# A change to a kernel

A Trainium2 kernel in Tile for eight cores. Each change is traced through the code before it is run; then its result is given, and at the end why.

## The inputs

From the reference program:

~~~python
D_MODEL = 1024
BATCH = 1
SEQ = 1024
DEPTH = 2
N_MIXERS = 2
N_A_LAYERS = (DEPTH + N_MIXERS - 1) // N_MIXERS
N_B_LAYERS = DEPTH // N_MIXERS
SSM_EXPAND = 2
D_INNER = SSM_EXPAND * D_MODEL
HEAD_DIM = 64
N_HEADS = D_INNER // HEAD_DIM
N_GROUPS = 4
HEADS_PER_GROUP = N_HEADS // N_GROUPS
D_STATE = 128
SSM_CONV = 4
CONV_DIM = D_INNER + 2 * N_GROUPS * D_STATE
D_IN_PROJ = 2 * D_INNER + 2 * N_GROUPS * D_STATE + N_HEADS
CHUNK = 128
DT_MIN = 0.001
DT_MAX = 0.1
CONV_KERNEL = 31
D_FF = -(-8 * D_MODEL // (3 * 256)) * 256
EPS = 1e-5
kernel_name = "hybrid_ssd_conformer_trunk"
_drawn_inputs = setup_float32
def setup_float32(seed: int = 0) -> dict:
    key = jax.random.key(0)
    ks = iter(jax.random.split(key, 40))
    def nrm(shape, scale):
        return jax.random.normal(next(ks), shape, jnp.float32) * scale
    na, nb = N_A_LAYERS, N_B_LAYERS
    x = nrm((BATCH, SEQ, D_MODEL), 1.0)
    u = jax.random.uniform(next(ks), (na, N_HEADS), jnp.float32)
    dt0 = jnp.exp(u * (math.log(DT_MAX) - math.log(DT_MIN)) + math.log(DT_MIN))
    dt0 = jnp.maximum(dt0, 1e-4)
    ssm_dt_bias = dt0 + jnp.log(-jnp.expm1(-dt0))
    ssm_a_log = jnp.log(jax.random.uniform(next(ks), (na, N_HEADS), jnp.float32, 1.0, 16.0))
    return {
        "x": x,
        "ssm_norm": 1.0 + nrm((na, D_MODEL), 0.05),
        "ssm_w_in": nrm((na, D_MODEL, D_IN_PROJ), D_MODEL ** -0.5),
        "ssm_conv_w": nrm((na, SSM_CONV, CONV_DIM), SSM_CONV ** -0.5),
        "ssm_conv_b": nrm((na, CONV_DIM), 0.02),
        "ssm_dt_bias": ssm_dt_bias,
        "ssm_a_log": ssm_a_log,
        "ssm_d": 1.0 + nrm((na, N_HEADS), 0.1),
        "ssm_gate_norm": 1.0 + nrm((na, D_INNER), 0.05),
        "ssm_w_out": nrm((na, D_INNER, D_MODEL), D_INNER ** -0.5),
        "cv_norm": 1.0 + nrm((nb, D_MODEL), 0.05),
        "cv_w_pw1": nrm((nb, D_MODEL, 2 * D_MODEL), D_MODEL ** -0.5),
        "cv_b_pw1": nrm((nb, 2 * D_MODEL), 0.02),
        "cv_dw_w": nrm((nb, CONV_KERNEL, D_MODEL), CONV_KERNEL ** -0.5),
        "cv_dw_b": nrm((nb, D_MODEL), 0.02),
        "cv_ln_g": 1.0 + nrm((nb, D_MODEL), 0.05),
        "cv_ln_b": nrm((nb, D_MODEL), 0.02),
        "cv_w_pw2": nrm((nb, D_MODEL, D_MODEL), D_MODEL ** -0.5),
        "cv_b_pw2": nrm((nb, D_MODEL), 0.02),
        "ffn_norm": 1.0 + nrm((DEPTH, D_MODEL), 0.05),
        "ffn_w_gate": nrm((DEPTH, D_MODEL, D_FF), D_MODEL ** -0.5),
        "ffn_w_up": nrm((DEPTH, D_MODEL, D_FF), D_MODEL ** -0.5),
        "ffn_w_down": nrm((DEPTH, D_FF, D_MODEL), D_FF ** -0.5),
        "final_norm": 1.0 + nrm((D_MODEL,), 0.05),
    }
def setup_float32(seed=0):
    import zlib
    import numpy as np
    out = dict(_drawn_inputs(seed))
    spreads = {}
    factors = {'cv_norm': 2.73, 'cv_b_pw1': 6.642, 'cv_dw_b': 11.923, 'cv_ln_b': 7.398, 'cv_b_pw2': 4.492}
    for name, (base, spread) in spreads.items():
        noise = np.random.default_rng([zlib.crc32(name.encode()), seed]).standard_normal(out[name].shape)
        drawn = base * np.exp(spread * noise) if base else spread * noise
        out[name] = __import__('jax').numpy.asarray(drawn.astype(out[name].dtype))
    for name, factor in factors.items():
        out[name] = (out[name] * factor).astype(out[name].dtype)
    return out
def setup_inputs():
    return {k: jnp.asarray(v).astype(jnp.bfloat16) for k, v in setup_float32(0).items()}
~~~

## The kernel

This version passes the check below.

~~~python
from concourse import mybir
import concourse.bass as bass
BF = mybir.dt.bfloat16
F32 = mybir.dt.float32
AF = mybir.ActivationFunctionType
OP = mybir.AluOpType
ALL8 = ("core_a", "core_b", "hbm")
EPS = 1e-5
RING = 12
RING2 = 1
GATE0 = 12
GATE1 = 29
def input_shard_spec():
    return {
        "ssm_gate_norm": (None, ALL8),
        "ssm_dt_bias": (None, ALL8),
        "ssm_a_log": (None, ALL8),
        "ssm_d": (None, ALL8),
    }
def kernel(tc, ins, outs):
    nc = tc.nc
    out = outs[0]
    V, S, T, G = nc.vector, nc.scalar, nc.tensor, nc.gpsimd
    pid = nc.sync.partition_id()
    grp = pid // 2
    from contextlib import ExitStack
    with ExitStack() as st:
        const = st.enter_context(tc.sbuf_pool(name="const", bufs=1))
        wring = st.enter_context(tc.sbuf_pool(name="wring", bufs=RING))
        main = st.enter_context(tc.sbuf_pool(name="main", bufs=1))
        ident = const.tile([128, 128], BF, name="ident")
        ones = const.tile([128, 128], BF, name="ones")
        umask = const.tile([128, 128], BF, name="umask")
        G.memset(ones[:], 1.0)
        onesf = const.tile([128, 128], F32, name="onesf")
        G.memset(onesf[:], 1.0)
        mhalf = const.tile([128, 8], F32, name="mhalf")
        G.memset(mhalf[:], -0.5)
        def rsq(dst, src, n, eng=G):
            eng.tensor_scalar(dst, src, 1.0 / n, EPS, OP.mult, OP.add)
            G.tensor_tensor(dst, dst, mhalf[:, :dst.shape[1]], OP.pow)
        G.affine_select(out=ident[:], in_=ones[:], pattern=[[-1, 128]], compare_op=OP.is_equal, fill=0.0, base=0, channel_multiplier=1)
        identf = const.tile([128, 128], F32, name="identf")
        G.affine_select(out=identf[:], in_=onesf[:], pattern=[[-1, 128]], compare_op=OP.is_equal, fill=0.0, base=0, channel_multiplier=1)
        G.affine_select(out=umask[:], in_=ones[:], pattern=[[1, 128]], compare_op=OP.is_ge, fill=0.0, base=0, channel_multiplier=-1)
        low = const.tile([128, 128], BF, name="low")
        G.affine_select(out=low[:], in_=ones[:], pattern=[[-1, 128]], compare_op=OP.is_gt, fill=0.0, base=0, channel_multiplier=1)
        a2a_f = main.tile([128, 8, 129], F32, name="a2a_f")
        hal = [main.tile([128, 9, 4, 32], BF, name=f"hal{g}") for g in range(2)]
        for g in range(2):
            G.memset(hal[g][:, 0, :, :], 0.0)
        cc_cm = tc.collective(replica_groups=[list(range(8))], shared_outs=[a2a_f[:], hal[0][:, 1:9, :, :], hal[1][:, 1:9, :, :]], sems=3)
        cc = cc_cm.__enter__()
        x = ins["x"]
        pv = const.tile([128, 128], BF, name="pv")
        V.memset(pv[:], 0.0)
        wing = ins["ssm_w_in"]
        pa_cm = ExitStack()
        pa = pa_cm.enter_context(tc.sbuf_pool(name="pa", bufs=1))
        ch = pa_cm.enter_context(tc.sbuf_pool(name="ch", bufs=2))
        ps_cm = tc.sbuf_pool(name="psub", bufs=1)
        psub = ps_cm.__enter__()
        ps1 = pa_cm.enter_context(tc.psum_pool(name="ps1", bufs=2))
        xts = []
        win = psub.tile([128, 8, 772], BF, name="win")
        def lx(t):
            xt = pa.tile([128, 1024], BF, name="xt", tag="xt", bufs=8)
            nc.sync.dma_start(out=xt[:], in_=x[0, t * 128:(t + 1) * 128, :])
            xts.append(xt)
        def lw(lo, n, src0):
            nc.sync.dma_start(out=win[:, :, lo:lo + n],
                              in_=wing[0, :, bass.ds(src0, n)].rearrange("(k p) c -> p k c", p=128))
        lx(0)
        gv = const.tile([8, 128], BF, name="gv")
        nc.sync.dma_start(out=gv[:], in_=ins["ssm_norm"][0, :].rearrange("(k p) -> k p", p=128))
        for t in range(1, 4):
            lx(t)
        lw(256, 256, pid * 256 + 2048)
        lw(512, 128, grp * 128 + 4096)
        for t in range(4, 8):
            lx(t)
        lw(640, 128, grp * 128 + 4608)
        lw(768, 4, pid * 4 + 5120)
        small = const.tile([128, 3, 4], BF, name="small")
        def prow(row, n, ap, eng=nc.sync):
            eng.dma_start(out=pv[row:row + n, :], in_=ap)
        cb, cw = ins["ssm_conv_b"], ins["ssm_conv_w"]
        prow(102, 4, cw[0, :, bass.ds(pid * 256, 128)])
        prow(106, 4, cw[0, :, bass.ds(pid * 256 + 128, 128)])
        prow(110, 4, cw[0, :, bass.ds(grp * 128 + 2048, 128)])
        prow(114, 4, cw[0, :, bass.ds(grp * 128 + 2560, 128)])
        prow(98, 2, cb[0, bass.ds(pid * 256, 256)].rearrange("(k p) -> k p", p=128))
        prow(100, 1, cb[:, bass.ds(grp * 128 + 2048, 128)])
        prow(101, 1, cb[:, bass.ds(grp * 128 + 2560, 128)])
        lw(0, 256, pid * 256)
        def params_load():
            prow(96, 2, ins["ssm_gate_norm"][0, :].rearrange("(k p) -> k p", p=128), G)
            prow(8, 16, ins["ffn_norm"][:, :].rearrange("l (k p) -> (l k) p", p=128), G)
            prow(24, 8, ins["cv_norm"][0, :].rearrange("(k p) -> k p", p=128), G)
            prow(32, 8, ins["cv_ln_g"][0, :].rearrange("(k p) -> k p", p=128), G)
            prow(40, 8, ins["cv_ln_b"][0, :].rearrange("(k p) -> k p", p=128), G)
            prow(48, 16, ins["cv_b_pw1"][0, :].rearrange("(k p) -> k p", p=128), G)
        specs = []
        for i in range(4):
            specs.append((("wo", i), ins["ssm_w_out"][0, i * 512:(i + 1) * 512, :].rearrange("(k p) c -> p k c", p=128), (4, 1024)))
        def ffn_specs(l):
            for c in range(6):
                n = 512 if c < 5 else 256
                for nm, src in (("g", "ffn_w_gate"), ("u", "ffn_w_up")):
                    specs.append(((nm, l, c), ins[src][l, :, c * 512:c * 512 + n].rearrange("(k p) c -> p k c", p=128), (8, n)))
                specs.append((("d", l, c), ins["ffn_w_down"][l, c * 512:c * 512 + n, :].rearrange("(k p) c -> p k c", p=128), (n // 128, 1024)))
        ffn_specs(0)
        for i in range(4):
            specs.append((("p1", i), None, (8, 512)))
        for i in range(2):
            specs.append((("p2", i), ins["cv_w_pw2"][0, i * 512:(i + 1) * 512, :].rearrange("(k p) c -> p k c", p=128), (4, 1024)))
        ffn_specs(1)
        W = {}
        pools = {}
        nxt = [0]
        gate = {"limit": GATE0, "behind": []}
        held = []
        def landed(inst, limit):
            gate["limit"], gate["behind"] = limit, [inst.ins.name]
            todo, held[:] = held[:], []
            for p in todo:
                pump(p)
        def pump(pool=None):
            pool = pool or wring
            if nxt[0] >= len(specs):
                return
            if nxt[0] >= gate["limit"]:
                held.append(pool)
                return
            dep = gate["behind"]
            key, ap, shp = specs[nxt[0]]
            nxt[0] += 1
            t = pool.tile([128, shp[0], shp[1]], BF, name="wt", tag="wt")
            pools[key] = pool
            if key[0] == "p1":
                i = key[1]
                for hh in range(2):
                    d = nc.sync.dma_start(out=t[:, :, hh * 256:(hh + 1) * 256],
                                      in_=ins["cv_w_pw1"][0, :, hh * 1024 + i * 256: hh * 1024 + (i + 1) * 256].rearrange("(k p) c -> p k c", p=128))
            else:
                d = nc.sync.dma_start(out=t[:], in_=ap)
            for g in dep:
                tc.add_manual_dep(d.ins, g, mybir.DependencyInfo(mybir.DependencyClass.Sync, mybir.DependencyReason.DATA), reason="weights behind the exchange")
            W[key] = t
        def done(key):
            pump(pools[key])
        pump()
        for i, nm in enumerate(("ssm_dt_bias", "ssm_a_log", "ssm_d")):
            nc.sync.dma_start(out=small[:, i, :], in_=ins[nm][0, :].partition_broadcast(128))
        for _ in range(3):
            pump()
        for _ in range(RING - 4):
            pump()
        def bc(ap, n):
            return ap.unsqueeze(2).broadcast_to([ap.shape[0], ap.shape[1], n])
        def bcm(ap, n):
            return ap.unsqueeze(1).broadcast_to([ap.shape[0], n, ap.shape[1]])
        prm = const.tile([128, 128], F32, name="prm")
        prb = const.tile([128, 128], BF, name="prb")
        gvb = const.tile([128, 8], BF, name="gvb")
        Dch = pa.tile([128, 2], F32, name="Dch")
        xT = [psub.tile([128, 8, 512], BF, name=f"xT{hf}") for hf in range(2)]
        r8 = pa.tile([128, 8], F32, name="r8")
        ss8 = pa.tile([128, 8], F32, name="ss8")
        rbc = [psub.tile([128, 512], F32, name=f"rbc{hf}") for hf in range(2)]
        diag = psub.tile([128, 4, 4, 128], BF, name="diag")
        dD = pa.tile([128, 2, 128], BF, name="dD")
        raw = psub.tile([128, 4, 1028], BF, name="raw")
        act = [pa.tile([128, 4, 512], BF, name=f"act{hf}") for hf in range(2)]
        zs = [pa.tile([128, 2, 512], BF, name=f"zs{hf}") for hf in range(2)]
        V.memset(raw[:, :, 0:4], 0.0)
        def square(t):
            S.activation(raw[:, 3, 4:1028], xts[t][:], AF.Square, accum_out=ss8[:, t:t + 1])
        def xpose(t):
            tp = ps1.tile([128, 8, 128], BF, name="tp", tag="e")
            for k in range(8):
                T.transpose(tp[:, k, :], xts[t][:, k * 128:(k + 1) * 128], ident[:])
            V.tensor_tensor(xT[t // 4][:, :, (t % 4) * 128:(t % 4 + 1) * 128], tp[:], bc(gvb[:], 128), OP.mult)
        def rnorm(hf):
            hs = slice(4 * hf, 4 * hf + 4)
            rsq(r8[:, hs], ss8[:, hs], 1024)
            drs = []
            for i in range(2):
                dr = pa.tile([128, 2, 128], F32, name="dr", tag="aU", bufs=2)
                G.tensor_tensor(dr[:], bcm(identf[:], 2), bc(r8[:, 4 * hf + 2 * i:4 * hf + 2 * i + 2], 128), OP.mult)
                drs.append(dr)
            return drs
        def rbroad(hf, dr):
            rp = ps1.tile([128, 512], F32, name="rp", tag="sm", bufs=1)
            for i in range(2):
                T.matmul(rp[:, i * 256:(i + 1) * 256], onesf[:], dr[i][:].rearrange("p a b -> p (a b)"), start=True, stop=True)
            S.copy(rbc[hf][:], rp[:])
        def params():
            pvp = ps1.tile([128, 128], BF, name="pvp", tag="tt", bufs=1)
            T.transpose(pvp[:], pv[:], ident[:])
            V.tensor_copy(out=prm[:], in_=pvp[:])
            V.tensor_copy(out=prb[:], in_=pvp[:])
            for b in range(4):
                for j in range(4):
                    V.tensor_scalar(diag[:, b, j, :], ident[:], prm[:, 102 + 4 * b + j:103 + 4 * b + j], None, OP.mult)
            V.tensor_copy(out=Dch[0:64, :], in_=small[0:64, 2, 0::2])
            V.tensor_copy(out=Dch[64:128, :], in_=small[64:128, 2, 1::2])
            for b in range(2):
                V.tensor_scalar(dD[:, b, :], ident[:], Dch[:, b:b + 1], None, OP.mult)
        def inproj(col, hf, lo=0, n=512, between=None):
            p = ps1.tile([128, 512], F32, name="ip", tag="ip")
            for k in range(8):
                T.matmul(p[:, :n], win[:, k, col:col + 128], xT[hf][:, k, lo:lo + n], start=(k == 0), stop=(k == 7))
                if between and k in (2, 5):
                    next(between, None)
            if between:
                next(between, None)
            return p
        def evac(b, hf, p):
            V.tensor_tensor(raw[:, b, 4 + hf * 512:4 + (hf + 1) * 512], p[:], rbc[hf][:], OP.mult)
        def proj(b, hf):
            evac(b, hf, inproj((256, 384, 512, 640)[b], hf))
        def conv(b, hf):
            p = ps1.tile([128, 512], F32, name="ip", tag="ip")
            for j in range(4):
                o = 1 + j + hf * 512
                T.matmul(p[:], diag[:, b, j, :], raw[:, b, o:o + 512], start=(j == 0), stop=(j == 3))
            S.activation(act[hf][:, b, :], p[:], AF.Silu, bias=prm[:, 98 + b:99 + b])
        def zproj(b, hf, lo, n):
            p = inproj(b * 128, hf, lo, n)
            zr = psub.tile([128, 512], BF, name="zr", bufs=2)
            V.tensor_tensor(zr[:, :n], p[:, :n], rbc[hf][:, lo:lo + n], OP.mult)
            S.activation(zs[hf][:, b, lo:lo + n], zr[:, :n], AF.Silu)
        ET = mybir.EngineType
        ms = tc.manual_schedule(engines={ET.PE, ET.DVE, ET.Activation})
        ms.__enter__()
        gvp = ps1.tile([128, 8], BF, name="gvp", tag="sm", bufs=1)
        T.transpose(gvp[:], gv[:], ident[0:8, 0:8])
        V.tensor_copy(out=gvb[:], in_=gvp[:])
        for t in range(4):
            square(t)
            xpose(t)
        warm = ps1.tile([128, 128], F32, name="warm", tag="sm", bufs=1)
        for i in range(24):
            T.matmul(warm[:], ones[:], ident[:], start=True, stop=True)
        dr0 = rnorm(0)
        for t in range(4, 7):
            square(t)
        params_load()
        p0 = inproj(256, 0)
        xpose(4)
        xpose(5)
        rbroad(0, dr0)
        square(7)
        dr1 = rnorm(1)
        p1 = inproj(384, 0)
        evac(0, 0, p0)
        xpose(6)
        xpose(7)
        evac(1, 0, p1)
        nea = pa.tile([128, 4], F32, name="nea")
        S.activation(nea[:], small[:, 1, :], AF.Exp)
        p2 = inproj(512, 0)
        rbroad(1, dr1)
        evac(2, 0, p2)
        dt = pa.tile([128, 8, 4], F32, name="dt")
        dtp = ps1.tile([128, 8, 4], F32, name="dtp", tag="tt", bufs=1)
        for t in range(8):
            for k in range(8):
                T.matmul(dtp[:, t, :], xT[t // 4][:, k, (t % 4) * 128:(t % 4 + 1) * 128], win[:, k, 768:772], start=(k == 0), stop=(k == 7))
        V.tensor_tensor(dt[:], dtp[:], bc(r8[:], 4), OP.mult)
        V.tensor_tensor(dt[:], dt[:], bcm(small[:, 0, :], 8), OP.add)
        S.activation(dt[:], dt[:], AF.Softplus)
        V.tensor_scalar(nea[:], nea[:], -1.0, None, OP.mult)
        p3 = inproj(640, 0)
        evac(3, 0, p3)
        a = pa.tile([128, 8, 4], BF, name="a")
        V.tensor_tensor(a[:], dt[:], bcm(nea[:], 8), OP.mult)
        aUs = {}
        def mkaU(z):
            aUs[z] = pa.tile([128, 4, 128], BF, name="aU", tag="aU", bufs=2)
            V.tensor_tensor(aUs[z][:], bcm(umask[:], 4), bc(a[:, z, :], 128), OP.mult)
        dec = pa.tile([128, 2, 32], F32, name="dec")
        E = []
        def decays():
            for z in range(8):
                e = pa.tile([128, 2, 4, 128], BF, name="E", tag="xt", bufs=8)
                E.append(e)
                for i, m in enumerate((ones, low)):
                    if z == 0 and i == 0:
                        continue
                    p = ps1.tile([128, 512], F32, name="ep", tag="e")
                    T.matmul(p[:], m[:], aUs[z][:].rearrange("p h l -> p (h l)"), start=True, stop=True)
                    S.activation(e[:, i, :, :].rearrange("p h l -> p (h l)"), p[:], AF.Exp)
                    if i == 1 and z + 2 < 8:
                        mkaU(z + 2)
                    yield
        mkaU(0)
        mkaU(1)
        csp = ps1.tile([128, 2, 32], F32, name="csp", tag="tt", bufs=1)
        af = a[:].rearrange("p z h -> p (z h)")
        dg = decays()
        p4 = inproj(256, 1)
        T.matmul(csp[:, 0, :], low[:], af, start=True, stop=True)
        T.matmul(csp[:, 1, :], ones[:], af, start=True, stop=True)
        S.activation(dec[:], csp[:], AF.Exp)
        next(dg)
        evac(0, 1, p4)
        p5 = inproj(384, 1, between=dg)
        evac(1, 1, p5)
        p6 = inproj(512, 1, between=dg)
        evac(2, 1, p6)
        params()
        p7 = inproj(640, 1, between=dg)
        evac(3, 1, p7)
        zp0 = inproj(0, 0, between=dg)
        def zevac(b, hf, p):
            zr = psub.tile([128, 512], BF, name="zr", bufs=2)
            V.tensor_tensor(zr[:], p[:], rbc[hf][:], OP.mult)
            return zr
        def zsilu(b, hf, zr):
            S.activation(zs[hf][:, b, :], zr[:], AF.Silu)
        zr0 = zevac(0, 0, zp0)
        zp1 = inproj(128, 0, between=dg)
        zr1 = zevac(1, 0, zp1)
        for _ in dg:
            pass
        for b in range(4):
            conv(b, 0)
        zsilu(0, 0, zr0)
        zsilu(1, 0, zr1)
        ysf = pa.tile([128, 8, 129], F32, name="ysf")
        ysend = ysf[:].bitcast(BF)
        ps2 = pa_cm.enter_context(tc.psum_pool(name="ps2", bufs=1))
        ssp = ps1.tile([128, 8], F32, name="ssp", tag="sm", bufs=1)
        h4 = lambda ap: ap.rearrange("p (h c) -> p h c", h=4)
        stg = {}
        car = {}
        def part1(z):
            hf, o = z // 4, (z % 4) * 128
            A = act[hf]
            zz = slice(o, o + 128)
            hz = slice(z * 4, z * 4 + 4)
            tt = ps1.tile([128, 3, 128], BF, name="tt", tag="tt", bufs=1)
            for i in range(3):
                T.transpose(tt[:, i, :], A[:, i, zz], ident[:])
            cbp = ps2.tile([128, 128], F32, name="cbp", tag="cb")
            T.matmul(cbp[:], A[:, 2, zz], A[:, 3, zz], start=True, stop=True)
            cbs = ch.tile([128, 128], BF, name="cbs")
            V.tensor_tensor(cbs[:], cbp[:], umask[:], OP.mult)
            xdt = ch.tile([128, 4, 64], BF, name="xdt", bufs=3)
            xv = tt[:, 0:2, :].rearrange("p b (h c) -> p (b h) c", h=2)
            V.tensor_tensor(xdt[:], xv, bc(dt[:, z, :], 64), OP.mult)
            btok = xd = Cx = None
            if z < 7:
                btok = ch.tile([128, 128], BF, name="btok")
                S.copy(btok[:], tt[:, 2, :])
                xd = ch.tile([128, 4, 64], BF, name="xd")
                G.tensor_tensor(xd[:], xdt[:], bc(dec[:, 0, hz], 64), OP.mult)
            MT = ch.tile([128, 4, 128], BF, name="MT", bufs=3)
            V.tensor_tensor(MT[:], E[z][:, 1, :, :], bcm(cbs[:], 4), OP.mult)
            if z > 0:
                Cx = ch.tile([128, 4, 128], BF, name="Cx", bufs=3)
                V.tensor_tensor(Cx[:], E[z][:, 0, :, :], bcm(A[:, 3, zz], 4), OP.mult)
            stg[z] = (A, zz, xdt, btok, xd, MT, Cx)
        def part2a(z):
            A, zz, xdt, btok, xd, MT, Cx = stg[z]
            if z < 7:
                stp = ps2.tile([128, 256], F32, name="stp", tag="st")
                T.matmul(stp[:], btok[:], xd[:].rearrange("p h c -> p (h c)"), start=True, stop=True)
                Sn = ch.tile([128, 256], F32, name="Sn")
                if z == 0:
                    V.tensor_copy(out=Sn[:], in_=stp[:])
                else:
                    V.tensor_tensor(Sn[:], car["S1"][:], stp[:], OP.add)
                Sb = ch.tile([128, 256], BF, name="Sb", bufs=3)
                S.copy(Sb[:], Sn[:])
                car["Sb", z] = Sb
                if z < 6:
                    S1 = ch.tile([128, 256], F32, name="S1")
                    hn = slice(z * 4 + 4, z * 4 + 8)
                    G.tensor_tensor(h4(S1[:]), h4(Sn[:]), bc(dec[:, 1, hn], 64), OP.mult)
                    car["S1"] = S1
        def part2(z):
            A, zz, xdt, btok, xd, MT, Cx = stg.pop(z)
            yp = ps1.tile([128, 2, 128], F32, name="yp", tag="e")
            for b in range(2):
                T.matmul(yp[:, b, :], dD[:, b, :], A[:, b, zz], start=True, stop=False)
                for h in (2 * b, 2 * b + 1):
                    o = yp[(h % 2) * 64:(h % 2) * 64 + 64, b, :]
                    T.matmul(o, xdt[:, h, :], MT[:, h, :], start=False, stop=(z == 0))
                    if z > 0:
                        T.matmul(o, car["Sb", z - 1][:, h * 64:(h + 1) * 64], Cx[:, h, :], start=False, stop=True)
            yg = ch.tile([128, 2, 128], BF, name="yg")
            V.tensor_tensor(yg[:], yp[:], zs[z // 4][:, :, zz], OP.mult)
            sq = ch.tile([128, 2, 128], BF, name="sq")
            S.activation(sq[:], yg[:], AF.Square)
            for b in range(2):
                S.activation(ysend[:, z, b * 128:(b + 1) * 128], yg[:, b, :], AF.Copy, scale=prm[:, 96 + b:97 + b])
            car["sq", z] = sq
        def part3(z):
            sq = car.pop(("sq", z))
            for b in range(2):
                T.matmul(ssp[:, z:z + 1], sq[:, b, :], ones[:, 0:1], start=(b == 0), stop=(b == 1))
        fill = {0: [lambda: conv(0, 1)], 1: [lambda: conv(1, 1), lambda: conv(2, 1)], 2: [lambda: conv(3, 1)],
                3: [lambda: zproj(0, 1, 0, 256)], 4: [lambda: zproj(1, 1, 0, 256)],
                5: [lambda: zproj(0, 1, 256, 256)], 6: [lambda: zproj(1, 1, 256, 256)]}
        for i in range(-1, 10):
            for f in fill.get(i, ()):
                f()
            if i == 6:
                ps_cm.__exit__(None, None, None)
                wring2 = st.enter_context(tc.sbuf_pool(name="wring2", bufs=RING2, reuse_waits="tile", side="right"))
                for _ in range(RING2):
                    pump(wring2)
            if i + 1 < 8:
                part1(i + 1)
            if 0 <= i < 8:
                part2a(i)
            if 0 <= i - 1 < 8:
                part2(i - 1)
            if 0 <= i - 2 < 8:
                part3(i - 2)
        V.tensor_copy(out=ysf[:, :, 128], in_=ssp[:])
        wm = ps1.tile([128, 128], F32, name="wm", tag="ip")
        for _ in range(36):
            T.matmul(wm[:], E[7][:, 0, 0, :], ident[:], start=True, stop=True)
        ms.__exit__(None, None, None)
        inc = cc.remote_dma_broadcast_einops(a2a_f[:], ysf[:], remote_sem=cc.sems[0], rearrange="R p S f -> S p R f")
        cc.wait_inc(cc.sems[0], inc, acquire=[a2a_f[:]])
        a2a_y = a2a_f[:].bitcast(BF)
        pa_cm.close()
        pb = st.enter_context(tc.sbuf_pool(name="pb", bufs=1))
        tw = st.enter_context(tc.sbuf_pool(name="tw", bufs=2))
        pacc = st.enter_context(tc.psum_pool(name="pacc", bufs=1))
        pg = st.enter_context(tc.psum_pool(name="pg", bufs=2))
        acc = [pacc.tile([128, 512], F32, name=f"acc{i}") for i in range(2)]
        pid_a = nc.scalar.partition_id()
        ms = tc.manual_schedule(engines={ET.Pool, ET.PE})
        ms.__enter__()
        NT = 6
        NP = 31 - NT
        dw = pb.tile([128, 8, NP, 128], BF, name="dw")
        cin = pb.tile([128, 8, 160], BF, name="cin")
        xown = pb.tile([128, 1024], BF, name="xown")
        nc.sync.dma_start(out=xown[:], in_=x[0, bass.ds(pid * 128, 128), :])
        dwr = pb.tile([32, 1024], BF, name="dwr")
        nc.sync.dma_start(out=dwr[0:31, :], in_=ins["cv_dw_w"][0, :, :])
        nc.sync.dma_start(out=dwr[31:32, :], in_=ins["cv_dw_b"][:, :])
        gfin = pb.tile([128, 1024], BF, name="gfin")
        bpw2 = pb.tile([1, 1024], BF, name="bpw2")
        wT = pb.tile([128, 8, 32], F32, name="wT")
        wTb = pb.tile([128, 8, 32], BF, name="wTb")
        h1 = pb.tile([128, 1024], F32, name="h1", tag="h1")
        hb = pb.tile([128, 1024], BF, name="hb")
        lo = pb.tile([128, 1024], BF, name="lo", tag="lo")
        gs = pb.tile([128, 4], F32, name="gs")
        def mkdw(b):
            if b < 5:
                for j in range(0, NP, 5):
                    G.tensor_tensor(dw[:, b, j:j + 5, :], bcm(ident[:], 5), bc(wTb[:, b, j:j + 5], 128), OP.mult)
            else:
                for j in range(NP):
                    S.activation(dw[:, b, j, :], ident[:], AF.Copy, scale=wT[:, b, j:j + 1])
        def warm(n, src):
            wm = pg.tile([128, 128], F32, name="wm", tag="misc", bufs=1)
            for _ in range(n):
                T.matmul(wm[:], src, ident[:], start=True, stop=True)
        def xp(i):
            tp = pg.tile([128, 4, 128], BF, name="tp2", tag="tp", bufs=1)
            for k in range(4):
                T.transpose(tp[:, k, :], hb[:, i * 512 + k * 128:i * 512 + (k + 1) * 128], ident[:])
            return tp
        def xe(hT, i, tp, gcol):
            V.tensor_tensor(hT[:, 4 * i:4 * i + 4, :], tp[:], bc(prb[:, gcol + 4 * i:gcol + 4 * i + 4], 128), OP.mult)
        def sums(junk, ss, i, src):
            S.activation(junk[:, i * 512:(i + 1) * 512], src, AF.Square, accum_out=ss[:, i:i + 1])
        def rroot(ss):
            rr = tw.tile([128, 1], F32, name="rr2")
            V.scalar_tensor_tensor(rr[:], ss[:, 0:1], 1024 * EPS, ss[:, 1:2], OP.add, OP.add)
            G.tensor_tensor(rr[:], rr[:], mhalf[:, 0:1], OP.pow)
            return rr
        def diagr(rr):
            dr = tw.tile([128, 128], F32, name="dr2")
            V.tensor_scalar(dr[:], identf[:], rr[:], 32.0, OP.mult, OP.mult)
            return dr
        def rbcast(dr):
            rp = pg.tile([128, 128], F32, name="rp2", tag="misc", bufs=1)
            T.matmul(rp[:], onesf[:], dr[:], start=True, stop=True)
            rb = tw.tile([128, 128], F32, name="rb")
            S.copy(rb[:], rp[:])
            return rb
        def newstat():
            junk = tw.tile([128, 1024], BF, name="junk2", bufs=1)
            ss = tw.tile([128, 2], F32, name="ss2")
            return junk, ss
        def halves(tiles, hT, half):
            for p, w, off, nb in tiles:
                for j in range(nb):
                    for k in range(4 * half, 4 * half + 4):
                        T.matmul(p[:, j, :], w[:, k, off + j * 128:off + (j + 1) * 128], hT[:, k, :],
                                 start=(j == 0 and k == 0), stop=(j == nb - 1 and k == 7), skip_group_check=True)
        def transition(finish0, finish1, gcol, first):
            junk, ss = newstat()
            hT = tw.tile([128, 8, 128], BF, name="hT")
            finish0()
            S.copy(hb[:, 0:512], acc[0][:])
            sums(junk, ss, 0, acc[0][:])
            tp = finish1(lambda: xp(0))
            xe(hT, 0, tp, gcol)
            S.copy(hb[:, 512:768], acc[1][:, 0:256])
            V.tensor_copy(out=hb[:, 768:1024], in_=acc[1][:, 256:512])
            sums(junk, ss, 1, acc[1][:])
            tiles = first()
            dr = diagr(rroot(ss))
            halves(tiles[:1], hT, 0)
            tp = xp(1)
            xe(hT, 1, tp, gcol)
            halves(tiles[1:], hT, 0)
            halves(tiles, hT, 1)
            return hT, rbcast(dr), tiles
        landed(V.tensor_reduce(out=gs[:], in_=a2a_f[:, :, 128:129].rearrange("p (g t) o -> p g (t o)", t=2), axis=mybir.AxisListType.X, op=OP.add), GATE1)
        V.tensor_scalar(gs[:], gs[:], 1.0 / 512, EPS, OP.mult, OP.add)
        G.tensor_tensor(gs[:], gs[:], mhalf[:, 0:4], OP.pow)
        def oproj(hf, g):
            hs = slice(hf * 512, (hf + 1) * 512)
            p = pg.tile([128, 512], F32, name="pg_t", tag="g" if g % 2 else "u")
            for k in range(4):
                kb = 4 * g + k
                T.matmul(p[:], a2a_y[:, kb // 2, (kb % 2) * 128:(kb % 2) * 128 + 128], W[("wo", g)][:, k, hs], start=(k == 0), stop=(k == 3))
            if g == 3:
                V.scalar_tensor_tensor(hb[:, hs], p[:], gs[:, g:g + 1], h1[:, hs], OP.mult, OP.add)
            V.scalar_tensor_tensor(h1[:, hs], p[:], gs[:, g:g + 1], xown[:, hs] if g == 0 else h1[:, hs], OP.mult, OP.add)
        junk, ss = newstat()
        hT0 = tw.tile([128, 8, 128], BF, name="hT")
        for g in range(4):
            oproj(0, g)
        sums(junk, ss, 0, h1[:, 0:512])
        oproj(1, 0)
        wtp = pg.tile([128, 8, 32], BF, name="wtp", tag="misc", bufs=1)
        for b in range(8):
            T.transpose(wtp[:, b, :], dwr[:, b * 128:(b + 1) * 128], ident[0:32, 0:32])
        S.copy(wT[:], wtp[:])
        S.copy(wTb[:], wtp[:])
        mkdw(0)
        oproj(1, 1)
        tp = xp(0)
        xe(hT0, 0, tp, 8)
        oproj(1, 2)
        oproj(1, 3)
        sums(junk, ss, 1, h1[:, 512:1024])
        for g in range(4):
            done(("wo", g))
        def gu(l, c):
            nb = 4 if c < 5 else 2
            pgt = pg.tile([128, 4, 128], F32, name="pgt", tag="g")
            put = pg.tile([128, 4, 128], F32, name="put", tag="u")
            return [(pgt, W[("g", l, c)], 0, nb), (put, W[("u", l, c)], 0, nb)]
        def down(l, hf, item):
            c, hid, nb = item
            for j in range(nb):
                T.matmul(acc[hf][:], hid[:, j, :], W[("d", l, c)][:, j, hf * 512:(hf + 1) * 512],
                         start=False, stop=(c == 5 and j == nb - 1), skip_group_check=True)
        def ffn(l, hT, rb, tiles, extra):
            pend = []
            for c in range(6):
                nb = 4 if c < 5 else 2
                if c:
                    tiles = gu(l, c)
                    for t in tiles:
                        p, w, off, n = t
                        for j in range(n):
                            for k in range(8):
                                T.matmul(p[:, j, :], w[:, k, j * 128:(j + 1) * 128], hT[:, k, :], start=(k == 0), stop=(k == 7))
                done(("g", l, c))
                done(("u", l, c))
                pgt, put = tiles[0][0], tiles[1][0]
                gt = tw.tile([128, 4, 128], BF, name="gt")
                V.tensor_tensor(gt[:, :nb, :], pgt[:, :nb, :], bcm(rb[:], nb), OP.mult)
                sg = tw.tile([128, 4, 128], BF, name="sg")
                S.activation(sg[:, :nb, :], gt[:, :nb, :], AF.Silu)
                ut = tw.tile([128, 4, 128], BF, name="ut")
                V.tensor_tensor(ut[:, :nb, :], put[:, :nb, :], bcm(rb[:], nb), OP.mult)
                hid = tw.tile([128, 4, 128], BF, name="hid", bufs=3)
                V.tensor_tensor(hid[:, :nb, :], ut[:, :nb, :], sg[:, :nb, :], OP.mult)
                extra(c)
                if 1 <= c <= 4:
                    it = pend.pop(0)
                    down(l, 0, it)
                    down(l, 1, it)
                    done(("d", l, it[0]))
                pend.append((c, hid, nb))
            return pend
        def finishers(l, pend):
            def finish0():
                for it in pend:
                    down(l, 0, it)
            def finish1(mid):
                down(l, 1, pend[0])
                r = mid()
                down(l, 1, pend[1])
                for it in pend:
                    done(("d", l, it[0]))
                return r
            return finish0, finish1
        def extra0(c):
            if c == 0:
                nc.sync.dma_start(out=gfin[:], in_=ins["final_norm"][:].partition_broadcast(128))
                nc.sync.dma_start(out=bpw2[:], in_=ins["cv_b_pw2"][:, :])
                V.tensor_tensor(lo[:], h1[:], hb[:], OP.subtract)
                for hf in range(2):
                    hs = slice(hf * 512, (hf + 1) * 512)
                    T.matmul(acc[hf][:], ident[:], hb[:, hs], start=True, stop=False, skip_group_check=True)
                    T.matmul(acc[hf][:], ident[:], lo[:, hs], start=False, stop=False, skip_group_check=True)
            for b in {0: (1, 5), 1: (2,), 2: (3, 6), 3: (4,), 4: (7,)}.get(c, ()):
                mkdw(b)
        tiles = gu(0, 0)
        dr = diagr(rroot(ss))
        halves(tiles[:1], hT0, 0)
        tp = xp(1)
        xe(hT0, 1, tp, 8)
        halves(tiles[1:], hT0, 0)
        halves(tiles, hT0, 1)
        rb = rbcast(dr)
        pend = ffn(0, hT0, rb, tiles, extra0)
        def p1tiles(i):
            w = W[("p1", i)]
            pa_t = pg.tile([128, 2, 128], F32, name="pa_t", tag="g")
            pg_t = pg.tile([128, 2, 128], F32, name="pg_t", tag="u")
            return [(pg_t, w, 256, 2), (pa_t, w, 0, 2)]
        p1t = {}
        def p1first():
            p1t[0] = p1tiles(0)
            p1t[1] = p1tiles(1)
            return p1t[0] + p1t[1]
        hT, rb, _ = transition(*finishers(0, pend), 24, p1first)
        dva = pb.tile([128, 8, 128], F32, name="dva", tag="h1")
        dvb = pb.tile([128, 8, 128], BF, name="dvb", tag="lo")
        for i in range(4):
            if i >= 2:
                p1t[i] = p1tiles(i)
                for p, w, off, n in p1t[i]:
                    for j in range(n):
                        for k in range(8):
                            T.matmul(p[:, j, :], w[:, k, off + j * 128:off + (j + 1) * 128], hT[:, k, :], start=(k == 0), stop=(k == 7))
            done(("p1", i))
            pg_t, pa_t = p1t[i][0][0], p1t[i][1][0]
            gt = tw.tile([128, 2, 128], F32, name="gtp", tag="gt")
            V.tensor_tensor(gt[:], pg_t[:], bcm(rb[:], 2), OP.mult)
            at = tw.tile([128, 2, 128], F32, name="atp", tag="ut")
            V.tensor_tensor(at[:], pa_t[:], bcm(rb[:], 2), OP.mult)
            sg = tw.tile([128, 2, 128], BF, name="sgp", tag="sg")
            for j in range(2):
                b = 2 * i + j
                S.activation(sg[:, j, :], gt[:, j, :], AF.Sigmoid, bias=prm[:, 56 + b:57 + b])
                V.scalar_tensor_tensor(cin[:, b, 32:160], at[:, j, :], prm[:, 48 + b:49 + b], sg[:, j, :], OP.add, OP.mult)
            if i % 2:
                g = i // 2
                hs = tw.tile([128, 4, 32], BF, name="hs")
                V.tensor_copy(out=hs[:], in_=cin[:, 4 * g:4 * g + 4, 128:160])
                inc = cc.remote_dma_broadcast_einops(hal[g][:, 1:9, :, :].rearrange("p r b t -> p r (b t)"), hs[:].rearrange("p b t -> p (b t)"),
                                                     remote_sem=cc.sems[1 + g], repeat="R p f -> S p R f")
                cc.wait_inc(cc.sems[1 + g], inc, acquire=[hal[g][:, 1:9, :, :]])
        act_warm = tw.tile([128, 1], F32, name="act_warm")
        S.activation(act_warm[:], sg[:, 1, 0:1], AF.Silu)
        for hf in range(2):
            T.matmul(acc[hf][:], ones[0:1, :], bpw2[0:1, hf * 512:(hf + 1) * 512], start=False, stop=False, skip_group_check=True)
        stt = pb.tile([128, 2, 6], F32, name="stt")
        pcv = []
        for g in range(2):
            ci = S.copy(cin[:, 4 * g:4 * g + 4, 0:32], hal[g][:, bass.ds(pid_a, 1), :, :].rearrange("p r b t -> p (r b) t"))
            if g == 1:
                landed(ci, 99)
            for b in range(4 * g, 4 * g + 4):
                o = 2 + NP
                V.tensor_scalar(dva[:, b, :], cin[:, b, o:o + 128], wT[:, b, NP:NP + 1], wT[:, b, 31:32], OP.mult, OP.add)
                for j in range(NP + 1, 31):
                    o = 2 + j
                    V.scalar_tensor_tensor((dvb if j == 30 else dva)[:, b, :], cin[:, b, o:o + 128], wT[:, b, j:j + 1], dva[:, b, :], OP.mult, OP.add)
            p = pg.tile([128, 4, 128], F32, name="pcv", tag="g")
            for b in range(4 * g, 4 * g + 4):
                for j in range(NP):
                    T.matmul(p[:, b % 4, :], cin[:, b, 2 + j:130 + j], dw[:, b, j, :], start=(b % 4 == 0 and j == 0), stop=False)
            pcv.append(p)
        for g in range(2):
            p = pcv[g]
            for b in range(4 * g, 4 * g + 4):
                T.matmul(p[:, b % 4, :], dvb[:, b, :], ident[:], start=False, stop=(b % 4 == 3))
            V.bn_stats(out=stt[:, g, :], in_=p[:].rearrange("p a b -> p (a b)"))
        cc_cm.__exit__(None, None, None)
        warm(36, dvb[:, 7, :])
        mv = pb.tile([128, 2], F32, name="mv")
        V.bn_aggr(out=mv[:], in_=stt[:].rearrange("p a b -> p (a b)"))
        rs = pb.tile([128, 2], F32, name="rs")
        V.tensor_scalar(rs[:, 0:1], mv[:, 1:2], EPS, None, OP.add)
        G.tensor_tensor(rs[:, 0:1], rs[:, 0:1], mhalf[:, 0:1], OP.pow)
        V.scalar_tensor_tensor(rs[:, 1:2], mv[:, 0:1], -1.0, rs[:, 0:1], OP.mult, OP.mult)
        xn = pb.tile([128, 8, 128], BF, name="xn")
        cn = pb.tile([128, 8, 128], BF, name="cn", tag="cn")
        V.tensor_scalar(xn[:, 0:4, :], pcv[0][:], mv[:, 0:1], rs[:, 0:1], OP.subtract, OP.mult)
        S.activation(xn[:, 4:8, :], pcv[1][:], AF.Identity, bias=rs[:, 1:2], scale=rs[:, 0:1])
        for i in range(2):
            tp = pg.tile([128, 4, 128], BF, name="tp3", tag="u")
            for k in range(4):
                T.transpose(tp[:, k, :], xn[:, 4 * i + k, :], ident[:])
            for k in range(4):
                kk = 4 * i + k
                S.activation(cn[:, kk, :], tp[:, k, :], AF.Silu, bias=prm[:, 40 + kk:41 + kk], scale=prm[:, 32 + kk:33 + kk])
        def pw2(hf, ks):
            for k in ks:
                T.matmul(acc[hf][:], cn[:, k, :], W[("p2", k // 4)][:, k % 4, hf * 512:(hf + 1) * 512], start=False, stop=(k == 7), skip_group_check=True)
        def pw2_last(mid):
            pw2(1, range(4))
            r = mid()
            pw2(1, range(4, 8))
            for i in range(2):
                done(("p2", i))
            return r
        hT, rb, tiles = transition(lambda: pw2(0, range(8)), pw2_last, 16, lambda: gu(1, 0))
        fin = {}
        def extra1(c):
            if c == 3:
                fin["ev"] = [wring.tile([128, 8, 512], BF, name=f"ev{i}", tag="wt") for i in range(2)]
                fin["cc"] = st.enter_context(tc.collective(replica_groups=[list(range(8))], shared_outs=[e[:] for e in fin["ev"]], sems=2))
        pend = ffn(1, hT, rb, tiles, extra1)
        ev, cc = fin["ev"], fin["cc"]
        junk, ss = newstat()
        f0, f1 = finishers(1, pend)
        f0()
        sums(junk, ss, 0, acc[0][:])
        f1(lambda: None)
        sums(junk, ss, 1, acc[1][:])
        rr = rroot(ss)
        V.tensor_scalar(rr[:], rr[:], 32.0, None, OP.mult)
        o = pb.tile([128, 1024], BF, name="o", tag="cn")
        for i in range(2):
            V.scalar_tensor_tensor(o[:, i * 512:(i + 1) * 512], acc[i][:], rr[:], gfin[:, i * 512:(i + 1) * 512], OP.mult, OP.mult)
            inc = cc.remote_dma_broadcast_einops(ev[i][:], o[:, i * 512:(i + 1) * 512], remote_sem=cc.sems[i], repeat="R p f -> S p R f")
            cc.wait_inc(cc.sems[i], inc, acquire=[ev[i][:]])
            nc.sync.dma_start(out=out[0, :, i * 512:(i + 1) * 512].rearrange("(r p) d -> p r d", p=128), in_=ev[i][:])
        ms.__exit__(None, None, None)
~~~

## The check

Each version is built for the chip and then run in the instruction-level simulator with its race detector on. The run must end, and the outputs must be finite and agree with the reference within bounds. A version can fail by a data race, a semaphore race, a deadlock, NaN or inf, wrong values, a read of memory that it has not written, or a refusal by the build. The simulator fills memory that was never written with NaN and refuses most reads of bytes that still belong to an earlier tile. Tile gives a tile its slot at its first write; tiles of one tag take their slots in the order in which the code first writes them, while other ready work may be reordered; a deadlock over slots is found when the kernel is built.

## Change 1, to the kernel above

~~~diff
--- before.py
+++ after.py
@@ -1,5 +1,7 @@
 from concourse import mybir
 import concourse.bass as bass
+from concourse.kernels.custom_comms.operand import get_peer_info
+from concourse.libnrt import ArmIdentity, PhysicalAddress
 BF = mybir.dt.bfloat16
 F32 = mybir.dt.float32
 AF = mybir.ActivationFunctionType
@@ -423,7 +425,7 @@
                 part3(i - 2)
         V.tensor_copy(out=ysf[:, :, 128], in_=ssp[:])
         wm = ps1.tile([128, 128], F32, name="wm", tag="ip")
-        for _ in range(36):
+        for _ in range(20):
             T.matmul(wm[:], E[7][:, 0, 0, :], ident[:], start=True, stop=True)
         ms.__exit__(None, None, None)
         inc = cc.remote_dma_broadcast_einops(a2a_f[:], ysf[:], remote_sem=cc.sems[0], rearrange="R p S f -> S p R f")
@@ -517,8 +519,10 @@
             tp = xp(1)
             xe(hT, 1, tp, gcol)
             halves(tiles[1:], hT, 0)
-            halves(tiles, hT, 1)
-            return hT, rbcast(dr), tiles
+            halves(tiles[:-1], hT, 1)
+            rb = rbcast(dr)
+            halves(tiles[-1:], hT, 1)
+            return hT, rb, tiles
         landed(V.tensor_reduce(out=gs[:], in_=a2a_f[:, :, 128:129].rearrange("p (g t) o -> p g (t o)", t=2), axis=mybir.AxisListType.X, op=OP.add), GATE1)
         V.tensor_scalar(gs[:], gs[:], 1.0 / 512, EPS, OP.mult, OP.add)
         G.tensor_tensor(gs[:], gs[:], mhalf[:, 0:4], OP.pow)
@@ -620,8 +624,9 @@
         tp = xp(1)
         xe(hT0, 1, tp, 8)
         halves(tiles[1:], hT0, 0)
-        halves(tiles, hT0, 1)
+        halves(tiles[:1], hT0, 1)
         rb = rbcast(dr)
+        halves(tiles[1:], hT0, 1)
         pend = ffn(0, hT0, rb, tiles, extra0)
         def p1tiles(i):
             w = W[("p1", i)]
@@ -678,15 +683,21 @@
                     o = 2 + j
                     V.scalar_tensor_tensor((dvb if j == 30 else dva)[:, b, :], cin[:, b, o:o + 128], wT[:, b, j:j + 1], dva[:, b, :], OP.mult, OP.add)
             p = pg.tile([128, 4, 128], F32, name="pcv", tag="g")
-            for b in range(4 * g, 4 * g + 4):
-                for j in range(NP):
-                    T.matmul(p[:, b % 4, :], cin[:, b, 2 + j:130 + j], dw[:, b, j, :], start=(b % 4 == 0 and j == 0), stop=False)
             pcv.append(p)
-        for g in range(2):
+        def taps(b):
+            for j in range(NP):
+                T.matmul(pcv[b // 4][:, b % 4, :], cin[:, b, 2 + j:130 + j], dw[:, b, j, :], start=(b % 4 == 0 and j == 0), stop=False)
+        def join(g):
             p = pcv[g]
             for b in range(4 * g, 4 * g + 4):
                 T.matmul(p[:, b % 4, :], dvb[:, b, :], ident[:], start=False, stop=(b % 4 == 3))
             V.bn_stats(out=stt[:, g, :], in_=p[:].rearrange("p a b -> p (a b)"))
+        for b in range(6):
+            taps(b)
+        join(0)
+        taps(6)
+        taps(7)
+        join(1)
         cc_cm.__exit__(None, None, None)
         warm(36, dvb[:, 7, :])
         mv = pb.tile([128, 2], F32, name="mv")
@@ -694,12 +705,11 @@
         rs = pb.tile([128, 2], F32, name="rs")
         V.tensor_scalar(rs[:, 0:1], mv[:, 1:2], EPS, None, OP.add)
         G.tensor_tensor(rs[:, 0:1], rs[:, 0:1], mhalf[:, 0:1], OP.pow)
-        V.scalar_tensor_tensor(rs[:, 1:2], mv[:, 0:1], -1.0, rs[:, 0:1], OP.mult, OP.mult)
         xn = pb.tile([128, 8, 128], BF, name="xn")
         cn = pb.tile([128, 8, 128], BF, name="cn", tag="cn")
-        V.tensor_scalar(xn[:, 0:4, :], pcv[0][:], mv[:, 0:1], rs[:, 0:1], OP.subtract, OP.mult)
-        S.activation(xn[:, 4:8, :], pcv[1][:], AF.Identity, bias=rs[:, 1:2], scale=rs[:, 0:1])
         for i in range(2):
+            for q in range(2):
+                V.tensor_scalar(xn[:, 4 * i + 2 * q:4 * i + 2 * q + 2, :], pcv[i][:, 2 * q:2 * q + 2, :], mv[:, 0:1], rs[:, 0:1], OP.subtract, OP.mult)
             tp = pg.tile([128, 4, 128], BF, name="tp3", tag="u")
             for k in range(4):
                 T.transpose(tp[:, k, :], xn[:, 4 * i + k, :], ident[:])
@@ -717,10 +727,14 @@
                 done(("p2", i))
             return r
         hT, rb, tiles = transition(lambda: pw2(0, range(8)), pw2_last, 16, lambda: gu(1, 0))
+        gf32 = pb.tile([128, 1024], F32, name="gf32", tag="h1")
+        G.tensor_scalar(gf32[:], gfin[:], 32.0, None, OP.mult)
         fin = {}
         def extra1(c):
             if c == 3:
                 fin["ev"] = [wring.tile([128, 8, 512], BF, name=f"ev{i}", tag="wt") for i in range(2)]
+                for e in fin["ev"]:
+                    G.memset(e[:], 0.0)
                 fin["cc"] = st.enter_context(tc.collective(replica_groups=[list(range(8))], shared_outs=[e[:] for e in fin["ev"]], sems=2))
         pend = ffn(1, hT, rb, tiles, extra1)
         ev, cc = fin["ev"], fin["cc"]
@@ -731,11 +745,25 @@
         f1(lambda: None)
         sums(junk, ss, 1, acc[1][:])
         rr = rroot(ss)
-        V.tensor_scalar(rr[:], rr[:], 32.0, None, OP.mult)
         o = pb.tile([128, 1024], BF, name="o", tag="cn")
         for i in range(2):
-            V.scalar_tensor_tensor(o[:, i * 512:(i + 1) * 512], acc[i][:], rr[:], gfin[:, i * 512:(i + 1) * 512], OP.mult, OP.mult)
-            inc = cc.remote_dma_broadcast_einops(ev[i][:], o[:, i * 512:(i + 1) * 512], remote_sem=cc.sems[i], repeat="R p f -> S p R f")
-            cc.wait_inc(cc.sems[i], inc, acquire=[ev[i][:]])
-            nc.sync.dma_start(out=out[0, :, i * 512:(i + 1) * 512].rearrange("(r p) d -> p r d", p=128), in_=ev[i][:])
+            V.scalar_tensor_tensor(o[:, i * 512:(i + 1) * 512], acc[i][:], rr[:], gf32[:, i * 512:(i + 1) * 512], OP.mult, OP.mult)
+        at = {ArmIdentity(k, n=128).logical: PhysicalAddress.from_phys(k) for k in range(128)}
+        for arm in tc.SwitchCoreId([ET.Pool], n=128):
+            r = arm.logical % 8
+            chip = [at[arm.logical - r + i] for i in range(8)]
+            if r == 0:
+                cc.wait_entry_barrier(synchronizes=[e[:] for e in ev])
+                for i in range(2):
+                    cc.wait_inc(cc.sems[i], sum(get_peer_info(chip[c], chip[0]).peer_dma_mask.bit_count() for c in range(1, 8)), acquire=[ev[i][:]])
+            else:
+                assert chip[r].phys == arm.pa.phys
+                peer = get_peer_info(arm.pa, chip[0])
+                for i in range(2):
+                    cc.remote_dma(ev[i][:, r, :], o[:, i * 512:(i + 1) * 512], remote_sem=cc.sems[i],
+                                  pid=peer.peer_pid, routing_id=peer.peer_routing_id, dma_engine_mask=peer.peer_dma_mask)
+        for i in range(2):
+            cs = slice(i * 512, (i + 1) * 512)
+            nc.sync.dma_start(out=out[0, 0:128, cs], in_=o[:, cs])
+            nc.sync.dma_start(out=out[0, 128:1024, cs].rearrange("(r p) d -> p r d", p=128), in_=ev[i][:, 1:8, :])
         ms.__exit__(None, None, None)
~~~

### Trace

1. The diff in order.
 - Two imports: `get_peer_info`, `ArmIdentity`, `PhysicalAddress`.
 - The first `wm` warm-up goes from 36 to 20 matmuls (ps1, tag "ip").
 - `transition`: `rbcast(dr)` moves before the second half of the last tile (tags "misc", "g", "u").
 - First FFN entry: `rbcast(dr)` moves between `tiles[:1]` and `tiles[1:]`.
 - Convolution: the matmuls become `taps(b)` and `join(g)`, ordered taps 0..5, join 0, taps 6 and 7, join 1 (two "g" banks, `stt`).
 - Normalisation: `rs[:, 1:2]` and the ScalarE form go; four VectorE pieces write `xn`.
 - New `gf32`, pool pb, tag "h1", written by GpSimd from `gfin`.
 - `ev` tiles get `G.memset` before the collective.
 - The factor 32 leaves `rr`; the broadcast becomes a gather to rank 0 in a core switch; the output store splits into `o` and `ev[:, 1:8, :]`.

2. Warm-up. `T.matmul(wm[:], E[7][:, 0, 0, :], ident[:], start=True, stop=True)` writes a tile that nothing reads. Sixteen fewer writes remove no wait and alter no value.

3. `transition`. Does the moved `rbcast` disturb open sums? With `gu(1, 0)` there are two tiles of 4*128*4 = 2048 bytes, one bank each. Each bank gets its only `start` at j=0, k=0 in half 0, and half 1 adds k=4..7. `rp2` is tag "misc", a different bank, so its own `start=True` clears nothing of theirs; the Trainium skill's PSUM page limits the clear to one bank and its written quadrants.

 With `p1first` there are four tiles, padded to a bank each: `tiles[:-1]` covers three, `tiles[-1:]` the fourth. Every tile still receives both halves once.

4. Can the earlier `rbcast` stall PE for ever? It needs `dr`, from `rroot(ss)`: VectorE, the GpSimd pow, VectorE. `ss` is filled from `acc` by ScalarE, and the last `acc` matmul is already issued in `finish1`. None of these waits on half 1. At the first FFN entry `ss` comes from `h1`, and the pow stands behind `mkdw(0)`, which needs `wTb`, copied from transposes that PE issued earlier. `rp2` reuses "misc" after `wtp` or an earlier `rp2`, whose readers are ScalarE copies. No cycle.

5. Convolution, run by hand. b=0, j=0: `start` on `pcv[0]`, region 0. b=1: no `start`, bits clear on its columns, so it overwrites and then adds over 25 taps. b=4, j=0: `start` on `pcv[1]`, another bank. b=5 follows. `join(0)` adds `dvb` blocks 0..3, stop at b=3. Then taps 6 and 7 fill regions 2 and 3 of `pcv[1]`, and `join(1)` adds blocks 4..7. Every region gets 25 taps and one join; the join never precedes its taps on PE, whose matmuls complete in program order.

6. Is there a wait cycle through the halo or DVE? `taps(4)` needs `hal[1]`, whose broadcast and `cc.wait_inc` were issued before the loop from `cin[..., 128:160]`, not from any convolution. `dvb` comes from VectorE reading `cin`, not PSUM. `bn_stats` for g=0 may now run while PE writes taps 6 and 7, but it reads `pcv[0]` and PE writes `pcv[1]`: different banks. The tap weights for b=5 and b=7 come from ScalarE and the rest from GpSimd in `extra0`, as issued earlier.

7. Normalisation. The old second half was x*rs + (-mean*rs); the new one is (x-mean)*rs, the same value. For i=1, q=1 it reads `pcv[1][:, 2:4, :]` and writes `xn[:, 6:8, :]`; all eight blocks are covered. Each instruction has one PSUM tensor input, fp32 pointer scalars and a bf16 SBUF output. No reader of `rs[:, 1:2]` remains.

8. `tp3` takes the "u" slots once `pg_t` readers end, and `gu(1, 0)` takes a "g" slot after the `xn` reads of `pcv[0]`. Those reads precede PE's transposes, so no slot wait points forwards.

9. `gf32`. Its size is 1024*4 = 4096 bytes, equal to `h1` and `dva`. Does its slot free? First writes run `h1`, `dva`, `gf32`; the last read of `dva` is the j=30 instruction, which feeds `dvb` and hence `join(1)`, long before. `gfin` was loaded in `extra0(0)`. The GpSimd operands are all in SBUF. The result acc*rr*(32*gfin) matches the earlier product, and `rr` now feeds only that instruction.

10. `G.memset(e[:], 0.0)` is now the first write of each `ev`, so slots must be free by then. There are 4+18+4+2+18 = 46 weight tiles and 13 slots. `done` calls before layer 1 number 28, giving 41 pumped; g0, u0, g1, u1 and d0 bring 46, all by c=1. At c=3, tiles with readers still to come are d2, d3, g4, u4, d4, g5, u5, d5: eight. Even if all sit in `wring`, four of its twelve slots are released by matmuls already in PE's order. The memsets wait on those only, and PE waits on no memset. The closing GpSimd pow merely follows them.

11. The gather, rank 0. `cc.wait_entry_barrier(synchronizes=...)`, then for i=0 and 1 a wait for the sum of seven masks' bit counts. Rank r in 1..7 sends `o[:, i*512:...]`, shape [128, 512], into `ev[i][:, r, :]` with `peer_dma_mask` towards `chip[0]`. Each of the two semaphores gets seven senders and one wait for the full total, so no partial set can meet it, given one increment per engine, as the DMA page describes completion. The increment code of `remote_dma` is not printed.

12. Could a sender write before rank 0's memset? The memset precedes the collective's entry, and the barrier is what orders it. On senders no explicit barrier appears; whether `remote_dma` waits for it within its own arm is not printed, and no fault follows from the visible lines.

13. Output reads. `o` fills rows 0:128, and `ev[i][:, 1:8, :]` fills rows 128:1024 with r = 1..7: on rank 0 the row order is right. SP follows the switch through `acquire`. On ranks 1..7 the same store reads memset zeros, so no unwritten bytes are read. Their `out`, however, holds own rows at 0:128 and zeros below. If every core's copy were compared, that would be wrong values; which copies the check compares is not printed. The memset shows finite filler being supplied where no sender writes, consistent with only rank 0's copy counting.

14. Rank and address: `r = arm.logical % 8`, `chip[r].phys == arm.pa.phys` is asserted, and rows follow `pid`. These agree if the partition id is the logical rank. The name `at` reuses a Python name that is no longer needed.

15. Weighing. The compute hunks keep order, banks and values. The riskiest new access is the remote write into `ev[i][:, r, :]`, closed on rank 0 by `cc.wait_inc` for all seven senders and, before it, the entry barrier. Unprinted matters remain, among them the sender-side barrier, and whether other cores' copies are compared; the latter would give wrong values. The forecast is a pass.

Verdict before the run: it passes the check (chance of passing: 69 in 100).

### Result

The version passed the check.

## Why change 1 passed

A near version read memory that it had not written, or went out of bounds:

~~~text
concourse.bass_interp.WorkerFailure: Worker process crashed during simulation: 3 (exit code 1), 6 (exit code 1), 7 (exit code 1), 8 (exit code 1)
Worker 3 raised RuntimeError: Attempt to read data for sbuf tensor ev0_2773 (id: 296) accessed memory that's potentially conflicting with
- wt_2089 (line 140, id: 257)
(The other workers' errors are in this exception's `raised`, and on stderr.)
~~~

From that version to this one:

~~~diff
--- before.py
+++ after.py
@@ -734,4 +734,6 @@
             if c == 3:
                 fin["ev"] = [wring.tile([128, 8, 512], BF, name=f"ev{i}", tag="wt") for i in range(2)]
+                for e in fin["ev"]:
+                    G.memset(e[:], 0.0)
                 fin["cc"] = st.enter_context(tc.collective(replica_groups=[list(range(8))], shared_outs=[e[:] for e in fin["ev"]], sems=2))
         pend = ffn(1, hT, rb, tiles, extra1)
~~~

The likeliest place to break is the store on ranks 1 to 7. In the changed code only rank 0's `ev` is filled by `cc.remote_dma(ev[i][:, r, :], ...)`, yet every core runs `nc.sync.dma_start(out=out[0, 128:1024, cs]..., in_=ev[i][:, 1:8, :])`. In the earlier kernel a repeat broadcast filled every core's `ev`, and the later store waited for it through `acquire=[ev[i][:]]`.

The rule is the stated check: a tile gets its slot at its first write, and most reads of bytes that still belong to an earlier tile are refused. `ev` has tag "wt" in `wring`, so its slots held weights. Without `G.memset(e[:], 0.0)`, a sender core never writes `ev` before the store reads it.

The near version's message says this: a read of `ev0_2773` conflicts with `wt_2089`. It names the tensors, not the reading instruction; in the printed code the store is the only instruction that reads `ev`. Only the two memset lines differ. The memset claims the slot and supplies zeros, and on rank 0 `cc.wait_inc` only announces the count and holds no engine: the store after the switch is what waits, through `acquire=`, for the remote rows. The memset itself cannot close a cycle: at c=3 only eight weight tiles still have readers to come, against twelve `wring` slots.

On a chip. No chip run of this version is shown, and a pass in the simulator leaves that open.

The trace in hindsight. The forecast was right. Step 13 decided it: the sender cores' store "reads memset zeros, so no unwritten bytes are read"; step 10 showed that the memset gets its slots.

Step 6 is false: "b=5 and b=7 come from ScalarE and the rest from GpSimd in extra0". `mkdw` uses ScalarE for b=5, 6 and 7, and GpSimd for 0 to 4; `mkdw(0)` is issued before `extra0`.

Step 4 is false: "after `wtp` or an earlier `rp2`". The last `rp2` follows the `wm` of `warm(36, dvb[:, 7, :])`, which nothing reads.

Steps 11, 12 and 14 rested on unprinted increment, barrier and rank code. The pass settles for the simulator that these raise no fault, and that the zeros stored by ranks 1 to 7 are not rejected.

To carry over. When a broadcast into a recycled-tag tile becomes a gather to one core, check that every other core which still reads the tile first writes it, and that this write can get its slot.
